# A change to a kernel

A Trainium2 kernel in Tile. Each change is traced through the code before it is run; then its result is given, and at the end why.

## The inputs

From the reference program:

~~~python
D_MODEL = 1024
BATCH = 1
SEQ = 512
DEPTH = 1
DEC_BATCH = 1
DEC_SEQ = 256
PAST_LEN = 128
N_HEADS = 8
QK_NOPE = 64
QK_ROPE = 32
V_HEAD = 64
Q_LORA = 384
KV_LORA = 256
ATTN_WIDTH = N_HEADS * V_HEAD
ROPE_THETA = 10000.0
Q_BLOCK = 128
ATTN_SCALE = (QK_NOPE + QK_ROPE) ** -0.5
CONV_CH = D_MODEL - ATTN_WIDTH
CONV_K = 31
CONV_PAD = (CONV_K - 1) // 2
IN_WIDTH = Q_LORA + KV_LORA + QK_ROPE + 2 * CONV_CH
MIX_WIDTH = ATTN_WIDTH + CONV_CH
D_FF = -(-8 * D_MODEL // (3 * 256)) * 256
EPS = 1e-6
kernel_name = "hymba_mla_conformer_encoder"
_first_inputs = setup_inputs
_narrow_inputs = setup_inputs
~~~

The reference program's inputs, by name, type and shape:

~~~text
x_prompt: float32 [1, 512, 1024]
x_sample: float32 [1, 256, 1024]
norm1_g: float32 [1, 1024]
w_in: float32 [1, 1024, 1696]
q_norm_g: float32 [1, 384]
w_uq: float32 [1, 384, 768]
kv_norm_g: float32 [1, 256]
w_ukv: float32 [1, 256, 1024]
dw_w: float32 [1, 31, 512]
dw_b: float32 [1, 512]
conv_ln_g: float32 [1, 512]
conv_ln_b: float32 [1, 512]
attn_out_g: float32 [1, 512]
conv_out_g: float32 [1, 512]
w_out: float32 [1, 1024, 1024]
norm2_g: float32 [1, 1024]
w_gate: float32 [1, 1024, 2816]
w_up: float32 [1, 1024, 2816]
w_down: float32 [1, 2816, 1024]
final_g: float32 [1024]
~~~

## The kernel

This version passes the check below. Parts that the changes do not touch are left out, as marked.

~~~python
import math
from contextlib import ExitStack
import numpy as np
import concourse.bass as bass
import concourse.tile as tile
from concourse import mybir
from concourse.masks import make_identity
from concourse._compat import with_exitstack
F32 = mybir.dt.float32
F32R = mybir.dt.float32r
BF16 = mybir.dt.bfloat16
AF = mybir.ActivationFunctionType
ALU = mybir.AluOpType
AX = mybir.AxisListType
PSUM = bass.MemoryType.PSUM
D = 1024
S0, S1 = 512, 256
T = S0 + S1
NB = T // 128
H, DN, DR, DV = 8, 64, 32, 64
DQ = DN + DR
QL, KL = 384, 256
CC = 512
KW = 31
PAD = 15
FF = 2816
NF = FF // 128
EPS = 1e-6
SCALE = DQ ** -0.5
C_G1, C_QG, C_KG, C_DW, C_DB, C_LG, C_LB, C_OG, C_COS, C_SIN = 0, 8, 11, 13, 137, 141, 145, 149, 157, 253
C_N = 349
RATE = {"A": 0.6, "B": 1.4, "C": 0.5, "D": 1.0, "S": 1.0, "F": 1.2}
SAMPLE_RATE = 0.2
TAPW = 4
# ... lines 35 to 51 left out
):
    nc = tc.nc
    ACT, DVE, POOL, PE = nc.scalar, nc.vector, nc.gpsimd, nc.tensor
    def pool(name, bufs=1, side="left", space=None, reuse="pool"):
        if space is None:
            cm = tc.tile_pool(name=name, bufs=bufs, side=side, reuse_waits=reuse)
        else:
            cm = tc.tile_pool(name=name, bufs=bufs, space=space, side=side, reuse_waits=reuse)
        es = ExitStack()
        p = es.enter_context(cm)
        return p, es.close
    cpool = ctx.enter_context(tc.tile_pool(name="cpool", bufs=1))
    small = ctx.enter_context(tc.tile_pool(name="small", bufs=4))
    stg = ctx.enter_context(tc.tile_pool(name="stg", bufs=4))
    arena = ctx.enter_context(tc.tile_pool(name="arena", bufs=1))
    dram = ctx.enter_context(tc.tile_pool(name="dram", bufs=1, space=bass.MemoryType.DRAM))
    NSA = 4608
    uid = [0]
    def nm(s):
        uid[0] += 1
        return f"{s}_{uid[0]}"
    def region(tag, cols, dtype):
        return arena.tile([128, cols], dtype, tag=tag, name=nm(tag))
    ra_ = region("ra", 12288, F32R)
    sas = [region(f"sa{i}", NSA, F32R) for i in range(2)]
    def load(src, cols):
        t = stg.tile([128, 1024], F32, tag="st", name=nm("st"))
        nc.sync.dma_start(t[:, :cols], src)
        return t
    last_act = [None]
    def split(dst_hi, dst_lo, src, scale=None):
        if scale is None:
            last_act[0] = ACT.copy(dst_hi, src)
            DVE.tensor_sub(dst_lo, src, dst_hi.bitcast(F32))
        else:
            ACT.activation(dst_hi, src, AF.Copy, scale=scale)
            DVE.scalar_tensor_tensor(dst_lo, src, scale, dst_hi.bitcast(F32), ALU.mult, ALU.subtract)
    def wsplit(wp, src, cols, scales=None):
        t = load(src, cols)
        hi, lo = wp(cols), wp(cols)
        if scales is None:
            split(hi, lo, t[:, :cols])
        else:
            n = cols // len(scales)
            for i, sc in enumerate(scales):
                sl = slice(i * n, (i + 1) * n)
                split(hi[:, sl], lo[:, sl], t[:, sl], sc)
        return hi, lo
    ident = cpool.tile([128, 128], F32, name="ident")
    make_identity(nc, ident)
    ones = cpool.tile([128, 128], F32, name="ones")
    DVE.memset(ones, 1.0)
    mhalf = cpool.tile([128, 8], F32, name="mhalf")
    DVE.memset(mhalf, -0.5)
    g1 = cpool.tile([128, 8], F32, name="g1")
    nc.scalar.dma_start(g1, cst[:, C_G1 : C_G1 + 8])
    c = cpool.tile([128, C_N], F32, name="c")
    r1 = cpool.tile([128, NB], F32, name="r1")
    r1sq = cpool.tile([128, NB], F32, name="r1sq")
    rsum = cpool.tile([128, NB, H], F32, name="rsum")
    asum = cpool.tile([128, NB, H], F32, name="asum")
    ngmx = cpool.tile([128, NB, H], F32, name="ngmx")
    fq = cpool.tile([128, NB], F32, name="fq")
    fms = cpool.tile([128, 2 * NB], F32, name="fms")
    def rpow(ms, scale, n, tag):
        v = small.tile([128, n], F32, tag=tag + "v", name=nm("v"))
        POOL.tensor_scalar(v, ms, scale, EPS, ALU.mult, ALU.add)
        r = small.tile([128, n], F32, tag=tag + "r", name=nm("r"))
        POOL.tensor_tensor(r, v, mhalf[:, :n], op=ALU.pow)
        return r
    SEQ = ((0, S0), (S0, S1))
    SB = ((0, 4), (4, 2))
    def rtiles(parts=128):
        at = {(0, 0): 0, (0, 1): 4096, (1, 0): 8192, (1, 1): 10240}
        return [
            [
                ra_[:parts, at[s, w] : at[s, w] + 8 * SEQ[s][1]].rearrange("p (k n) -> p k n", k=8)
                for w in range(2)
            ]
            for s in range(2)
        ]
    def sa(off, cols):
        i = off // NSA
        return sas[i][:, off - i * NSA : off - i * NSA + cols]
# ... lines 136 to 140 left out
    def wab(cols=1024):
        i = wturn[0] % 12
        wturn[0] += 1
        if i < 8:
            return sa(i // 4 * NSA + i % 4 * 1024, cols)
        return wab2.tile([128, cols], F32R, tag="w", name=nm("w"))
# ... lines 147 to 149 left out
    acc = [[accp.tile([128, n], F32, tag=f"acc{s}{i}", name=f"acc{s}{i}") for i in range(4)] for s, (_, n) in enumerate(SEQ)]
    u = [
        [up.tile([128, n + 2 * PAD], F32, tag=f"u{s}", name=f"u{s}{i}", bufs=4) for i in range(4)]
# ... lines 153 to 159 left out
    def conv_chunk(i, j):
        return wsplit(wab, wconv[i, j], 1024)
    ss = small.tile([128, NB], F32, tag="ss", name="ss")
    xr = [xrp.tile([128, D], F32, tag="xr", name=nm("xr"), bufs=2) for _ in range(NB)]
# ... lines 164 to 166 left out
    slab = [
        [acc[s][k // 2] if k % 2 else u[s][k // 2][:, PAD : PAD + n] for s, (_, n) in enumerate(SEQ)]
        for k in range(8)
    ]
    t0 = stg.tile([128, 1024], F32, tag="st", name=nm("st"))
    for k in range(8):
# ... lines 173 to 177 left out
        for s, (o, n) in enumerate(SEQ):
            (nc.scalar if k == 0 else nc.sync).dma_start(slab[k][s], xT[:, k, o : o + n])
        if k == 5:
            nc.sync.dma_start(c, cst)
# ... lines 182 to 191 left out
    rb = ta.tile([128, T], F32, name="rb")
    def build_rb():
        v1 = small.tile([128, NB], F32, tag="v1", name="v1")
        DVE.tensor_scalar(v1, ss, 1.0, EPS, ALU.mult, ALU.add)
        POOL.tensor_tensor(r1, v1, mhalf[:, :NB], op=ALU.pow)
        DVE.tensor_mul(r1sq, r1, r1)
        pr = [psA.tile([128, 512], F32, tag="p", name=nm("prb")) for _ in range(2)]
        for b in range(NB):
            dg = ta.tile([128, 128], F32, tag="dg", name=nm("dg"), bufs=3)
            DVE.tensor_scalar_mul(dg, ident, r1[:, b : b + 1])
            PE.matmul(pr[b // 4][:, (b % 4) * 128 : (b % 4 + 1) * 128], ones, dg, start=True, stop=True)
        for s, (o, n) in enumerate(SEQ):
            ACT.activation(rb[:, o : o + n], pr[s][:, :n], AF.Copy, scale=0.5)
    def conv_taps(i, s):
        w = lambda j: c[:, C_DW + i * KW + j : C_DW + i * KW + j + 1]
        n = SEQ[s][1]
        a, us = acc[s][i], u[s][i]
        ACT.activation(a, us[:, :n], AF.Identity, bias=c[:, C_DB + i : C_DB + i + 1], scale=w(0))
        for j in range(1, KW):
            yield n / 512, lambda j=j: DVE.scalar_tensor_tensor(a, us[:, j : j + n], w(j), a, ALU.mult, ALU.add)
    taps = [[], []]
    def next_tap(s):
        while taps[s]:
            g = taps[s].pop(0)
            nxt = next(g, None)
            if nxt is not None:
                taps[s].insert(min(TAPW - 1, len(taps[s])), g)
                return nxt
        return None
    pace = {"rate": 0.0, "due": 0.0, "s": SAMPLE_RATE}
    def tap_some(t):
        pace["due"] += t * (pace["rate"] if taps[0] else pace["rate"] * pace["s"])
        while pace["due"] > 0:
            nxt = next_tap(0) or next_tap(1)
            if nxt is None:
                pace["due"] = 0.0
                return
            cost, issue = nxt
            pace["due"] -= cost
            issue()
    def tap_all(s):
        while True:
            nxt = next_tap(s)
            if nxt is None:
                return
            nxt[1]()
    def pinned(ins):
        if pin[0]:
            tc.keep_in_program_order(ins)
    pin = [False]
    def mm(out, lhsT, rhs, start, stop):
        pinned(PE.matmul(out, lhsT, rhs, start=start, stop=stop))
        n = rhs.shape[-1]
        tap_some(n / 2400 * (4 if rhs.dtype == F32 else 1))
    pcs = {}
    pace["rate"] = RATE["A"]
    def glu(i):
        for s, (o, n) in enumerate(SEQ):
            t1 = ta.tile([128, 512], F32, tag="t1", name=nm("t1"), bufs=2)
            t2 = ta.tile([128, 512], F32, tag="t2", name=nm("t2"), bufs=2)
            DVE.tensor_mul(t1[:, :n], pcs[i][1][s], rb[:, o : o + n])
            ACT.activation(t1[:, :n], t1[:, :n], AF.Tanh)
            DVE.tensor_mul(t2[:, :n], pcs[i][0][s], rb[:, o : o + n])
            DVE.scalar_tensor_tensor(
                u[s][i][:, PAD : PAD + n], t1[:, :n], 1.0, t2[:, :n], ALU.add, ALU.mult
            )
            taps[s].append(conv_taps(i, s))
    WTN = [960] * 4 + [768] * 2
    wt_ch = []
    def wt_load():
        j = len(wt_ch)
        wt_ch.append(wsplit(wab, wtm[:, j * 960 : j * 960 + WTN[j]], WTN[j]))
    for i in range(4):
        pp = [psA.tile([128, 512], F32, tag="p", name=nm("pc")) for _ in range(3)]
        ps = [[pp[0], pp[2][:, :256]], [pp[1], pp[2][:, 256:]]]
        for k in range(8):
            hi, lo = wc[i, k // 4]
            if i == 1 and k == 6:
                build_rb()
                glu(0)
            if 0 < i < 3 and k % 4 == 3:
                wc[i + 1, k // 4] = conv_chunk(i + 1, k // 4)
            if i == 3 and k in (1, 3, 5, 6, 7):
                wt_load()
            if i > 1 and k == 1:
                glu(i - 1)
            for ag in range(2):
                o = (k % 4) * 256 + ag * 128
                for wt, w in ((hi, 0), (hi, 1), (lo, 0)):
                    for s in range(2):
                        mm(
                            ps[ag][s], wt[:, o : o + 128], hT[s][w][:, k, :],
                            start=(k == 0 and wt is hi and w == 0 and (s == 0 or ag == 0)),
                            stop=(k == 7 and wt is lo and (s == 0 or ag == 1)),
                        )
        pcs[i] = ps
# ... lines 288 to 291 left out
    def ring(p):
        return lambda cols: p.tile([128, cols], F32R, tag="w", name=nm("w"))
# ... lines 294 to 296 left out
    def wkv_load():
        kk = len(wkv)
        wkv.append(wsplit(ring(wkvp), wukv[:, kk, :], 1024, [c[:, C_KG + kk : C_KG + kk + 1]]))
    cq = [[cTp.tile([128, 3, n], F32R, name=f"cq{s}{w}") for w in range(2)] for s, (_, n) in enumerate(SEQ)]
    ck = [[cTp.tile([128, 2, n], F32R, name=f"ck{s}{w}") for w in range(2)] for s, (_, n) in enumerate(SEQ)]
    krope = cTp.tile([128, NB, DQ], F32, name="krope")
    POOL.memset(krope[:, :, :DN], 0.0)
    def rope(dst, src, b, n, tp):
        cs = c[:, None, C_COS + b * 16 : C_COS + (b + 1) * 16].to_broadcast([128, 2 * n, 16])
        sn = c[:, None, C_SIN + b * 16 : C_SIN + (b + 1) * 16].to_broadcast([128, 2 * n, 16])
        if tp is None:
            t_ = stg.tile([128, 1024], F32, tag="st", name=nm("st"))
# ... lines 309 to 312 left out
        else:
            tcs = tp.tile([128, n, 2, 16], F32, tag=f"rc{n}", name=nm("rc"), bufs=2)
            tsn = tp.tile([128, n, 2, 16], F32, tag=f"rs{n}", name=nm("rs"), bufs=2)
# ... lines 316 to 324 left out
    def loc(b):
        s = b // 4
        return s, slice((b % 4) * 128, (b % 4 + 1) * 128)
    def tm_mm(b, hook=None):
        pq = psA.tile([128, 512], F32, tag="p", name=nm("pq"))
        pt = psA.tile([128, 512], F32, tag="p", name=nm("pt"))
        s, bs = loc(b)
        for k in range(8):
            if k == 1 and hook:
                hook()
            jq, oq = cqw[k]
            jt, ot = tlw[k]
            for x, w in ((0, 0), (0, 1), (1, 0)):
                st, sp = (k == 0 and x == 0 and w == 0), (k == 7 and x == 1)
                ht = hT[s][x][:, k, bs]
                mm(pq[:, :QL], ht, wt_ch[jq][w][:, oq : oq + QL], start=st, stop=sp)
                mm(pt[:, :288], ht, wt_ch[jt][w][:, ot : ot + 288], start=st, stop=sp)
        ms = small.tile([128, 2], F32, tag="ms", name=nm("ms"))
        scr = tb_.tile([128, QL], BF16, tag="scr", name=nm("scr"), bufs=1)
        zq = tb_.tile([128, QL], F32, tag="zq", name=nm("zq"), bufs=2)
        zk = tb_.tile([128, KL], F32, tag="zk", name=nm("zk"), bufs=2)
        kr = tb_.tile([128, DR], F32, tag="kr", name=nm("kr"), bufs=2)
# ... lines 347 to 351 left out
        fk = small.tile([128, 1], F32, tag="fk", name=nm("fk"))
# ... lines 353 to 357 left out
    def tm_tr(b):
        zq, zk = zs.pop(b)
        s, bs = loc(b)
        p1 = psA.tile([128, 512], F32, tag="p", name=nm("ptq"))
        p2 = psA.tile([128, 512], F32, tag="p", name=nm("ptk"))
        for k in range(2):
            PE.transpose(p2[:, k * 128 : (k + 1) * 128], zk[:, k * 128 : (k + 1) * 128], ident)
        for k in range(3):
            PE.transpose(p1[:, k * 128 : (k + 1) * 128], zq[:, k * 128 : (k + 1) * 128], ident)
        split(ck[s][0][:, :, bs], ck[s][1][:, :, bs], p2[:, :256].rearrange("p (k n) -> p k n", k=2))
        split(cq[s][0][:, :, bs], cq[s][1][:, :, bs], p1[:, :384].rearrange("p (k n) -> p k n", k=3))
    for b in range(NB):
        tm_mm(b, (lambda: glu(3)) if b == 0 else None)
        if b == 0:
            ta_close()
# ... lines 373 to 379 left out
    def kr_up(s):
        b0, nb = SB[s]
        n = SEQ[s][1]
        pk = psA.tile([128, 512], F32, tag="p", name=nm("pkr"))
        for b in range(nb):
            PE.transpose(pk[:DQ, b * 128 : (b + 1) * 128], krope[:, b0 + b, :], ident)
        kh, kl = kT[s][0][DN:DQ], kT[s][1][DN:DQ]
        ACT.copy(kh[:, 0, :], pk[DN:DQ, :n])
        DVE.tensor_sub(kl[:, 0, :], pk[DN:DQ, :n], kh[:, 0, :].bitcast(F32))
    def kr_copy(s, h):
        if h < H:
            for t in kT[s]:
                ACT.copy(t[DN:DQ, h, :], t[DN:DQ, 0, :].bitcast(F32))
    def q_up(b):
        s, bs = loc(b)
        pp = [psA.tile([128, 512], F32, tag="p", name=nm("pqu")) for _ in range(2)]
        for kk in range(3):
            for x, w in ((0, 0), (0, 1), (1, 0)):
                for n in range(2):
                    mm(
                        pp[n][:, :384], cq[s][x][:, kk, bs], wq[kk][w][:, n * 384 : (n + 1) * 384],
                        start=(kk == 0 and x == 0 and w == 0), stop=(kk == 2 and x == 1),
                    )
        for n in range(2):
            ACT.activation(qt[b][:, n * 384 : (n + 1) * 384], pp[n][:, :384], AF.Copy, scale=fq[:, b : b + 1])
        if b >= 4:
            q_rope(b)
    def q_rope(b):
        qr = qt[b].rearrange("p (h d) -> p h d", h=H)[:, :, DN:]
        rope(qr, qr, b, H, None)
    def v_up(b):
        s, bs = loc(b)
        pv = psA.tile([128, 512], F32, tag="p", name=nm("pv"))
        for kk in range(2):
            for x, w in ((0, 0), (0, 1), (1, 0)):
                mm(
                    pv, ck[s][x][:, kk, bs], wkv[kk][w][:, 512:1024],
                    start=(kk == 0 and x == 0 and w == 0), stop=(kk == 1 and x == 1),
                )
        ACT.copy(vt[b], pv)
    def k_up(p, s):
        n = SEQ[s][1]
        pp = psA.tile([128, 512], F32, tag="p", name=nm("pku"))
        for kk in range(2):
            for w, x in ((0, 0), (0, 1), (1, 0)):
                mm(
                    pp[:, :n], wkv[kk][w][:, p * 128 : (p + 1) * 128], ck[s][x][:, kk, :],
                    start=(kk == 0 and w == 0 and x == 0), stop=(kk == 1 and w == 1),
                )
        hd = [(kT[s][0][:DN, 2 * p + j, :], kT[s][1][:DN, 2 * p + j, :], pp[j * DN : (j + 1) * DN, :n]) for j in range(2)]
        for hi, lo, src in hd:
            ACT.copy(hi, src)
        for hi, lo, src in hd:
            DVE.tensor_sub(lo, src, hi.bitcast(F32))
    for p in range(4):
        k_up(p, 0)
    wab_close()
    vp, v_close = pool("vp", side="right")
    qturn = [0]
    def wqt(cols):
        qturn[0] += 1
        return sa(4608 + (qturn[0] - 1) * 768, cols)
    vt = [vp.tile([128, H * DV], F32, tag=f"v{b}", name=f"vt{b}") for b in range(NB)]
    sas[0] = region("sa0", NSA, F32)
    qt = [sa(b * 768, 768) for b in range(NB)]
    wq = [wsplit(wqt, wuq[:, kk, :], 768, [c[:, C_QG + kk : C_QG + kk + 1]]) for kk in range(3)]
    for b in range(4):
        v_up(b)
        if b == 1:
            tm_tr(NB - 1)
    kr_up(0)
    q_up(0)
    for p in range(4):
        k_up(p, 1)
    kr_up(1)
    for b in (4, 5):
        v_up(b)
    for j, b in enumerate((4, 5, 1, 2, 3)):
        q_up(b)
        for h in (2 * j + 1, 2 * j + 2):
            kr_copy(1, h)
    wkvp_close()
    tb_close()
    cT_close()
    psA_close()
    pace["rate"] = RATE["D"]
    atp, at_close = pool("atp", reuse="tile")
    tmp, tmp_close = pool("tmp", reuse="tile")
    dp, dp_close = pool("dp", reuse="tile")
    xp, xp_close = pool("xp", side="right")
    psD, psD_close = pool("psD", space=PSUM, reuse="tile")
    psX, psX_close = pool("psX", space=PSUM, side="right", reuse="tile")
    TAGS = {
        "s": [(psD, "s", 1), (psX, "sx", 2), (psX, "sx", 2)],
        "t": [(psD, "t", 1), (psX, "tx", 1)],
        "o": [(psD, "o", 1)],
        "l": [(psD, "l", 1), (psX, "lx", 1)],
    }
    turn = {"s": 0, "t": 0, "o": 0, "l": 0}
    def pst(kind, name):
        ch = TAGS[kind]
        p, tag, bufs = ch[turn[kind] % len(ch)]
        turn[kind] += 1
        return p.tile([128, 512], F32, tag=tag, name=nm(name), bufs=bufs)
    attnT = [atp.tile([128, 4, n], F32, name=f"attnT{s}") for s, (_, n) in enumerate(SEQ)]
    rc = cpool.tile([128, NB], F32, name="rc")
    ra = cpool.tile([128, NB], F32, name="ra")
    def acc_cols(s, i, b=None):
        return acc[s][i] if b is None else acc[s][i][:, b * 128 : (b + 1) * 128]
    cz = {}
    def conv_ln(b):
        s = b // 4
        pt = pst("l", "pcl")
        for i in range(4):
            pinned(PE.transpose(pt[:, i * 128 : (i + 1) * 128], acc_cols(s, i, b % 4), ident))
        bst = small.tile([128, 6], F32, tag="bst", name=nm("bst"))
        mv = small.tile([128, 2], F32, tag="mv", name=nm("mv"))
        DVE.bn_stats(bst, pt)
        DVE.bn_aggr(mv, bst)
        rs = rpow(mv[:, 1:2], 1.0, 1, "ln")
        nmr = small.tile([128, 1], F32, tag="nmr", name=nm("nmr"))
        POOL.tensor_scalar(nmr, mv[:, 0:1], rs, -1.0, ALU.mult, ALU.mult)
        z = up.tile([128, CC], F32, tag="u0", name=nm("z"), bufs=4)
        ACT.activation(z, pt, AF.Identity, bias=nmr, scale=rs)
        cz[b] = z
    prcs = {}
    def conv_act1(s, i):
        b0, nb = SB[s]
        n = SEQ[s][1]
        pt = pst("l", "pca")
        for b in range(nb):
            pinned(PE.transpose(pt[:, b * 128 : (b + 1) * 128], cz[b0 + b][:, i * 128 : (i + 1) * 128], ident))
        if s == 0:
            yt = tmp.tile([128, 512], F32, tag="th", name=nm("yt"), bufs=3)
            th = tmp.tile([128, 512], F32, tag="th", name=nm("th"), bufs=3)
        else:
            h = slice(i % 2 * 256, i % 2 * 256 + 256)
            if i == 0:
                prcs["y"] = tmp.tile([128, 512], F32, tag="th", name=nm("yt"), bufs=3)
            if i % 2 == 0:
                prcs["h"] = tmp.tile([128, 512], F32, tag="th", name=nm("th"), bufs=3)
            yt, th = prcs["y"][:, h], prcs["h"][:, h]
        g, bb = c[:, C_LG + i : C_LG + i + 1], c[:, C_LB + i : C_LB + i + 1]
        ACT.activation(yt[:, :n], pt[:, :n], AF.Identity, bias=bb, scale=g)
        ACT.activation(th[:, :n], yt[:, :n], AF.Tanh, scale=0.5)
        d = acc_cols(s, i)
        DVE.scalar_tensor_tensor(d, th[:, :n], 1.0, yt[:, :n], ALU.add, ALU.mult)
        ACT.activation(th[:, :n], d, AF.Square, scale=0.5 * CC ** -0.5)
        prcs[s, i] = th
    def conv_act2(s, i):
        b0, nb = SB[s]
        if i == 0:
            prcs[s] = pst("o", "prc")
        pr, th = prcs[s], prcs.pop((s, i))
        for b in range(nb):
            mm(
                pr[:, 2 * b : 2 * b + 2], th[:, b * 128 : (b + 1) * 128], ones[:, :2],
                start=(i == 0 and b == 0), stop=(i == 3 and b == nb - 1),
            )
        if i < 3:
            return
        v = small.tile([128, 4], F32, tag="rcv", name=nm("rcv"))
        DVE.tensor_scalar(
            v[:, :nb], pr[:, : 2 * nb].rearrange("p (b two) -> p b two", two=2)[:, :, 0],
            1.0, EPS, ALU.mult, ALU.add,
        )
        bs = slice(b0, b0 + nb)
        POOL.tensor_tensor(rc[:, bs], v[:, :nb], mhalf[:, :nb], op=ALU.pow)
        POOL.tensor_scalar(rc[:, bs], rc[:, bs], 0.5, None, ALU.mult)
    zat = {}
    def attn_norm(b):
        attn_norm1(b)
        attn_norm2(b)
    def attn_norm1(b):
        s, bs = loc(b)
        pt = pst("l", "pan")
        for i in range(4):
            pinned(PE.transpose(pt[:, i * 128 : (i + 1) * 128], attnT[s][:, i, bs], ident))
        zat[b] = z = up.tile([128, CC], F32, tag="u0", name=nm("z"), bufs=4)
        DVE.tensor_mul(
            z.rearrange("p (h d) -> p h d", h=H),
            pt.rearrange("p (h d) -> p h d", h=H),
            rsum[:, b, :].unsqueeze(2).to_broadcast([128, H, DV]),
        )
    def attn_norm2(b):
        s, bs = loc(b)
        z = zat.pop(b)
        p2 = pst("l", "pcb")
        for i in range(4):
            pinned(PE.transpose(p2[:, i * 128 : (i + 1) * 128], z[:, i * 128 : (i + 1) * 128], ident))
        split(mT[s][0][:, :4, bs], mT[s][1][:, :4, bs], p2.rearrange("p (k n) -> p k n", k=4))
        ms = small.tile([128, 1], F32, tag="cms", name=nm("cms"))
        th = tmp.tile([128, CC], F32, tag="th", name=nm("th"), bufs=3)
        ACT.activation(th, z, AF.Square, scale=CC ** -0.5, accum_out=ms)
        v = small.tile([128, 1], F32, tag="crv", name=nm("v"))
        POOL.tensor_scalar(v, ms, 1.0, EPS, ALU.mult, ALU.add)
        POOL.tensor_tensor(ra[:, b : b + 1], v, mhalf[:, :1], op=ALU.pow)
    sas[1] = region("sa1", NSA, F32)
    PT_ = [sa(NSA + i * 512, 512) for i in (8,)]
    PT_ += [dp.tile([128, 512], F32, tag=f"PT{i}", name=f"PT{i}") for i in range(7)]
    ptile = [0]
    def pt_tile():
        ptile[0] += 1
        return PT_[(ptile[0] - 1) % 8]
    units = [(1, (2 * p, 2 * p + 1)) for p in range(H // 2)] + [(0, (h,)) for h in range(H)]
    qTs, Ps, PTs = {}, {}, {}
    pturn = [0]
    def st_q(un):
        s, hs = units[un]
        b0, nb = SB[s]
        pt = pst("t", "ptq")
        for j, h in enumerate(hs):
            for b in range(nb):
                o = (j * nb + b) * 128
                PE.transpose(pt[:DQ, o : o + 128], qt[b0 + b][:, h * DQ : (h + 1) * DQ], ident)
        qh = dp.tile([DQ, 512], F32R, tag="qh", name=nm("qh"), bufs=2)
        ql = dp.tile([DQ, 512], F32R, tag="ql", name=nm("ql"), bufs=2)
        split(qh, ql, pt[:DQ, :])
        qTs[un] = qh, ql
    def st_s(un):
        s, hs = units[un]
        b0, nb = SB[s]
        n = SEQ[s][1]
        m = len(hs)
        qh, ql = qTs.pop(un)
        Ps[un] = []
        for b in range(nb):
            ps = pst("s", "pss")
            P = sa(NSA + (pturn[0] % 8) * 512, 512)
            pturn[0] += 1
            for j, h in enumerate(hs):
                q_ = slice((j * nb + b) * 128, (j * nb + b + 1) * 128)
                js = slice(j * n, (j + 1) * n)
                kh, kl = kT[s][0][:, h, :], kT[s][1][:, h, :]
                mm(ps[:, js], qh[:, q_], kh, start=True, stop=False)
                mm(ps[:, js], qh[:, q_], kl, start=False, stop=False)
                mm(ps[:, js], ql[:, q_], kh, start=False, stop=True)
            mx = ngmx[:, b0 + b, hs[0] : hs[0] + m]
            DVE.tensor_reduce(mx, ps.rearrange("p (j n) -> p j n", j=m), AX.X, ALU.max, negate=True)
            for j, h in enumerate(hs):
                js = slice(j * n, (j + 1) * n)
                ACT.activation(
                    P[:, js], ps[:, js], AF.Exp,
                    bias=ngmx[:, b0 + b, h : h + 1], accum_out=asum[:, b0 + b, h : h + 1],
                )
            Ps[un].append(P)
    def st_t(un):
        s, hs = units[un]
        nb = SB[s][1]
        n = SEQ[s][1]
        P = Ps.pop(un)
        PTs[un] = []
        for kt in range(nb):
            pt = pst("t", "ptp")
            for j in range(len(hs)):
                for b in range(nb):
                    o = (j * nb + b) * 128
                    PE.transpose(pt[:, o : o + 128], P[b][:, j * n + kt * 128 : j * n + (kt + 1) * 128], ident)
            PT = pt_tile()
            ACT.copy(PT, pt)
            PTs[un].append(PT)
    def st_v(un):
        s, hs = units[un]
        b0, nb = SB[s]
        n = SEQ[s][1]
        p = hs[-1] // 2
        po = pst("o", "po")
        for kt in range(nb):
            for j in range(2):
                h = 2 * p + j
                PT = PTs[un - 1 + j][kt] if s == 0 else PTs[un][kt][:, j * n : (j + 1) * n]
                mm(
                    po[j * DV : (j + 1) * DV, :n], vt[b0 + kt][:, h * DV : (h + 1) * DV], PT,
                    start=(kt == 0), stop=(kt == nb - 1),
                )
        ACT.copy(attnT[s][:, p, :], po[:, :n])
    def unit_step(i):
        if i < 4:
            kr_copy(0, 2 * i + 1)
            kr_copy(0, 2 * i + 2)
        if i + 1 < len(units):
            st_q(i + 1)
        if i < len(units):
            st_s(i)
        if i >= 1:
            st_t(i - 1)
            s, hs = units[i - 1]
            if hs[-1] % 2 == 1:
                st_v(i - 1)
            if hs[-1] == H - 1:
                bs = slice(SB[s][0], SB[s][0] + SB[s][1])
                DVE.reciprocal(rsum[:, bs, :], asum[:, bs, :])
    x1 = {}
    xall = xp.tile([128, NB * D], F32, name="xall")
    def load_x(b):
        x1[b] = xall[:, b * D : (b + 1) * D]
        nc.sync.dma_start(x1[b], xtok[b * 128 : (b + 1) * 128, :])
    def mtiles(off):
        return [
            [
                ra_[:, off[s] + w * 4 * n : off[s] + (w + 1) * 4 * n].rearrange("p (k n) -> p k n", k=4)
                for w in range(2)
            ]
            for s, (_, n) in enumerate(SEQ)
        ]
    mT = mtiles((0, 4096))
    cvT = mtiles((8192, 6144))
    def conv_split(s):
        for k in range(4):
            split(cvT[s][0][:, k, :], cvT[s][1][:, k, :], acc[s][k])
    def og(k):
        return c[:, C_OG + k : C_OG + k + 1]
    def conv_w(o):
        sas[o] = region(f"sa{o}", NSA, F32R)
        at = iter([o * 4608 + i * 1024 for i in range(4)])
        return [wsplit(lambda cols: sa(next(at), cols), wout[o, kp], 1024, [og(2 * kp), og(2 * kp + 1)]) for kp in (2, 3)]
    def out_mm(p, b, t, w):
        s, bs = loc(b)
        for k in range(4):
            wk = w(k)
            for x, y_ in ((0, 0), (0, 1), (1, 0)):
                mm(p, t[s][x][:, k, bs], wk[y_], start=(k == 0 and x == 0 and y_ == 0), stop=(k == 3 and x == 1))
    def out_add(p, b, o, f):
        xs = x1[b][:, o * 512 : (o + 1) * 512]
        DVE.scalar_tensor_tensor(xs, p, f[:, b : b + 1], xs, ALU.mult, ALU.add)
    def out_conv(b, o, wc_, p):
        def w(k):
            return [t[:, (k % 2) * 512 : (k % 2 + 1) * 512] for t in wc_[k // 2]]
        out_mm(p, b, cvT, w)
        out_add(p, b, o, rc)
    def oc(b, o):
        out_conv(b, o, wc1 if o else wc0, pst("s", "pe"))
    st_q(0)
    for i in range(len(units) + 1):
        unit_step(i)
        if i < 3:
            pin[0] = True
            for b in (2 * i, 2 * i + 1) if i < 2 else ():
                q_rope(b)
            pin[0] = False
        if i == LN0:
            tap_all(0)
            pace["s"] = 1.0
            pin[0] = True
            conv_ln(0)
            conv_ln(1)
            pin[0] = False
        elif i == LN0 + 1:
            conv_ln(2)
            conv_ln(3)
        elif i == LN0 + 2:
            for k in range(4):
                conv_act1(0, k)
                conv_act2(0, k)
            for b in range(NB):
                load_x(b)
        elif i == LN0 + 4:
            attn_norm(4)
            attn_norm(5)
            conv_split(0)
        elif i == LN0 + 7:
            wc0 = conv_w(0)
    oc(0, 0)
    oc(1, 0)
    wc1 = conv_w(1)
    pin[0] = True
    TAGS["l"] += TAGS["t"]
    TAGS["s"].append(TAGS["o"][0])
    attn_norm1(0)
    attn_norm1(1)
    oc(2, 0)
    attn_norm2(0)
    attn_norm2(1)
    attn_norm1(2)
    attn_norm1(3)
    oc(3, 0)
    attn_norm2(2)
    attn_norm2(3)
    TAGS["s"].pop()
    oc(0, 1)
    tap_all(1)
    oc(1, 1)
    conv_ln(4)
    conv_ln(5)
    oc(2, 1)
    for k in range(4):
        conv_act1(1, k)
    oc(3, 1)
    for k in range(4):
        conv_act2(1, k)
    conv_split(1)
    psX_close()
    psD_close()
    ps8, ps8_close = pool("ps8", space=PSUM, reuse="tile")
    def in_turn(tiles):
        at = [0]
        def take(*_):
            at[0] += 1
            return tiles[(at[0] - 1) % len(tiles)]
        return take
    bank = in_turn([ps8.tile([128, 512], F32, tag=f"g{i}", name=f"bank{i}") for i in range(8)])
    for b in (4, 5):
        out_conv(b, 0, wc0, bank("pe"))
        out_conv(b, 1, wc1, bank("pe"))
    dp_close()
    tmp_close()
    at_close()
    u_close()
    acc_close()
    rawp, raw_close = pool("rawp", reuse="tile")
    wp2, wp2_close = pool("wp2", side="right", reuse="tile")
    et, et_close = pool("et", side="right", reuse="tile")
    g2 = et.tile([128, D], F32, tag="g2", name="g2")
    nc.sync.dma_start(g2, rows[0:1, :].to_broadcast([128, D]))
    HT = 384
    def blk(t, i):
        return t[:, i * 1536 : (i + 1) * 1536].rearrange("p (k n) -> p k n", k=4)
    wxp, wx_close = pool("wxp", reuse="tile")
    wring = in_turn([wp2.tile([128, 512], F32R, tag=f"w{i}", name=f"wr{i}") for i in range(16)])
    vring = in_turn(vt)
    sring = in_turn([stg.tile([128, 1024], F32, tag="st", name=f"sr{i}") for i in range(4)])
    def w2(cols=512):
        return wring()[:, :cols]
    def v_tile(cols=512):
        return vring()[:, :cols]
    def load_t(src, cols):
        t = sring()
        nc.sync.dma_start(t[:, :cols], src)
        return t
    raw = [[rawp.tile([128, 4, HT], F32, tag=f"b{i}{j}", name=f"b{i}{j}") for j in range(2)] for i in range(2)]
    B11, B21, B22 = [[blk(sas[(2 * i + w) // 3], (2 * i + w) % 3) for w in range(2)] for i in range(3)]
    T2, T4, T3, T1 = [[blk(ra_, 2 * i + w) for w in range(2)] for i in range(4)]
    parts = {(0, 0): B11, (1, 0): B21, (1, 1): B22}
    x1d = [dram.tile([128, D], F32, name=f"x1d{b}") for b in range(NB)]
    def attn_w(o):
        ws = []
        for kp in range(2):
            t = load_t(wout[o, kp], 1024)
            for i in range(2):
                hi, lo = w2(), w2()
                split(hi, lo, t[:, i * 512 : (i + 1) * 512], og(2 * kp + i))
                ws.append((hi, lo))
        return ws
    def out_attn(b, o, w):
        p = bank("pa")
        out_mm(p, b, mT, lambda k: w[k])
        out_add(p, b, o, ra)
    sqs = {}
    def x1_norm(b):
        ms = small.tile([128, 2], F32, tag="nms", name=nm("nms"))
        halves = [slice(q * 512, (q + 1) * 512) for q in range(2)]
        sqs[b] = sq = [v_tile() for q in range(2)]
        for q in range(2):
            junk = et.tile([128, 512], BF16, tag="jk", name=nm("jk"))
            ACT.activation(junk, x1[b][:, halves[q]], AF.Square, scale=1.0 / 32.0, accum_out=ms[:, q : q + 1])
            DVE.tensor_mul(sq[q], x1[b][:, halves[q]], g2[:, halves[q]])
        nc.sync.dma_start(x1d[b], x1[b])
        v = small.tile([128, 1], F32, tag="nmv", name=nm("nmv"))
        POOL.tensor_scalar(v, ms[:, 0:1], ms[:, 1:2], EPS, ALU.add, ALU.add)
        r = small.tile([128, 1], F32, tag="nmr2", name=nm("nmr2"))
        POOL.tensor_tensor(r, v, mhalf[:, :1], op=ALU.pow)
        DVE.tensor_scalar_mul(sq[1], sq[1], r)
        ACT.activation(sq[0], sq[0], AF.Copy, scale=r)
    def x1_turn(b):
        th, bs = b // 3, slice((b % 3) * 128, (b % 3 + 1) * 128)
        sq = sqs.pop(b)
        for q in range(2):
            pt = bank("pft")
            for k in range(4):
                pinned(PE.transpose(pt[:, k * 128 : (k + 1) * 128], sq[q][:, k * 128 : (k + 1) * 128], ident))
            src = pt.rearrange("p (k n) -> p k n", k=4)
            ACT.copy(raw[q][th][:, :, bs], src)
            if (q, th) in parts:
                h, l = parts[q, th]
                split(h[:, :, bs], l[:, :, bs], src)
    def t_blocks(i):
        bs = slice(i * 128, (i + 1) * 128)
        return bs, [raw[q][h][:, :, bs] for q, h in ((0, 0), (0, 1), (1, 0), (1, 1))]
    def t_sums(i):
        bs, (b11, b12, b21, b22) = t_blocks(i)
        t = v_tile().rearrange("p (k n) -> p k n", k=4)
        DVE.tensor_sub(t, b22, b12)
        split(T3[0][:, :, bs], T3[1][:, :, bs], t)
        DVE.tensor_sub(b12, b11, b12)
        split(T1[0][:, :, bs], T1[1][:, :, bs], b12)
        DVE.scalar_tensor_tensor(b22, b12, -1.0, b22, ALU.mult, ALU.subtract)
        DVE.tensor_add(b21, b22, b21)
    def t_split2(i):
        bs, (b11, b12, b21, b22) = t_blocks(i)
        split(T2[0][:, :, bs], T2[1][:, :, bs], b22)
        split(T4[0][:, :, bs], T4[1][:, :, bs], b21)
    x_pair = in_turn([xall[:, i * 768 : (i + 1) * 768].rearrange("p (t n) -> p t n", t=2) for i in range(8)])
    def wpair(src):
        hi, lo = w2(), w2()
        split(hi, lo, src)
        return hi, lo
    def prod(w, t, name):
        p = bank(name)[:, :HT]
        for k in range(4):
            ks = slice(k * 128, (k + 1) * 128)
            for i, j in ((0, 0), (0, 1), (1, 0)):
                mm(
                    p, w[i][:, ks], t[j][:, k, :],
                    start=(k == 0 and i == 0 and j == 0), stop=(k == 3 and i == 1),
                )
        return p
    KA, KB = slice(0, 512), slice(512, 1024)
    units_g = {}
    def g_m1(f, g, w=None):
        units_g[f] = A = x_pair()
        ACT.copy(A[:, 0, :], prod(w or wpair(g[:, KA]), B11, "m1"))
    def g_m2(f, g, w=None):
        m1, c11 = units_g[f][:, 0, :], units_g[f][:, 1, :]
        DVE.tensor_add(c11, prod(w or wpair(g[:, KB]), B21, "m2"), m1)
        ACT.activation(c11, c11, AF.Silu)
        if f < NFILL:
            nc.sync.dma_start(filld[f], units_g[f])
    def g_rest(f, g, u, m2):
        A = units_g[f]
        if f < NFILL:
            A = x_pair()
            nc.sync.dma_start(A, filld[f])
        m1, sg = A[:, 0, :], A[:, 1, :]
        Bt, Ct = x_pair(), x_pair()
        if f >= NP:
            At = x_pair()
            nc.sync.dma_start(At, actd[f - NP])
        v3, c22, v2, c12 = Bt[:, 0, :], Bt[:, 1, :], Ct[:, 0, :], Ct[:, 1, :]
        s1, s2, s3, s4 = [v_tile() for _ in range(4)]
        DVE.tensor_add(s1, u[:, KA], u[:, KB])
        DVE.tensor_add(s2, g[:, KA], s1)
        DVE.tensor_add(s3, g[:, KA], u[:, KA])
        DVE.tensor_add(s4, g[:, KB], s2)
        if f == 0:
            p5 = prod(wpair(s1), T1, "p5")
            p7 = prod(wpair(s3), T3, "p7")
            DVE.tensor_add(v2, prod(wpair(s2), T2, "p6"), m1)
        else:
            DVE.tensor_add(v2, prod(wpair(s2), T2, "p6"), m1)
            p5 = prod(wpair(s1), T1, "p5")
# ... lines 920 to 929 left out
        if f < NP:
# ... lines 931 to 934 left out
            nc.sync.dma_start(sumd[2][f], v2)
        else:
            i = f - NP
            a12, a22 = act1[:, i, 0, :], act1[:, i, 1, :]
# ... lines 939 to 947 left out
    NP = NF // 2
    NFILL = 8
    filld = [dram.tile([128, 2, HT], F32, name=f"filld{f}") for f in range(NFILL)]
    sumd = [[dram.tile([128, HT], F32, name=f"sumd{i}_{f}") for f in range(NP)] for i in range(4)]
    actd = [dram.tile([128, 2, HT], F32, name=f"actd{f}") for f in range(NP)]
    wa = [attn_w(o) for o in range(2)]
    wx = [wxp.tile([128, 512], F32R, name=f"wx{i}") for i in range(2)]
    def both(b):
        for o in range(2):
            out_attn(b, o, wa[o])
        x1_norm(b)
# ... lines 959 to 967 left out
    def gs_load(f):
        if f < NFILL:
            gs[f] = load_t(wgu[f, 0], 1024)
    def prep(f):
        if f < NFILL:
            gw[f] = [wpair(gs[f][:, ks]) for ks in (KA, KB)]
# ... lines 974 to 984 left out
    prep(1)
    behind = {0: lambda: t_sums(2), 1: lambda: t_sums(0), 2: lambda: t_split2(1), 3: lambda: t_split2(2), 4: lambda: t_split2(0)}
    for f in range(NFILL):
        gs_load(f + 3)
# ... lines 989 to 1000 left out
    act1 = kp_.tile([128, NP, 2, HT], F32, name="act1")
# ... lines 1002 to 1011 left out
    NQ = (NP + 1) // 2
    ADD, SUB = ALU.add, ALU.subtract
    def w_load(i, j, q):
        n = min(2, NP - 2 * q)
        t = sring().rearrange("p (f c) -> p f c", f=2)
        src = wdn[i * NP + 2 * q : i * NP + 2 * q + n, :, j * 512 : (j + 1) * 512]
        nc.sync.dma_start(t[:, :n, :], src.rearrange("f p c -> p f c"))
        return t
    def a_load(q, srcs, a=None):
        if a is None:
            a = aring()
        for f, i in pairs(q):
            nc.sync.dma_start(a[:, i, :], srcs[f])
        return a
    def pairs(q):
        return [(f, f - 2 * q) for f in range(2 * q, min(2 * q + 2, NP))]
    def h_mm(p, f, b, al, wl):
        for x, y_ in ((0, 0), (0, 1), (1, 0)):
            mm(
                p, al[x][:, b * 128 : (b + 1) * 128], wl[y_],
                start=(f == 0 and x == 0 and y_ == 0), stop=(f == NP - 1 and x == 1),
            )
    def h_one(ps, f, a, w):
        al = [w2(HT) for _ in range(2)]
        split(al[0], al[1], a)
        wl = wpair(w)
        for b in range(3):
            h_mm(ps[b], f, b, al, wl)
    def x_half(b, o):
        return x1[b][:, o * 512 : (o + 1) * 512]
    def h_add1(p, b, o, op=ADD):
        xs = x_half(b, o)
        DVE.tensor_tensor(xs, xs, p, op=op)
    def h_adds(ps, th, o, op=ADD):
        return [lambda b=b: h_add1(ps[b], 3 * th + b, o, op) for b in range(3)]
    def m_adds(ps):
        return [lambda b=b: DVE.tensor_add(ms_[b], ps[b], ms_[b]) for b in range(3)]
    def fins(th, o):
        return [lambda b=b: fin_half(b, o) for b in range(3 * th, 3 * th + 3)]
    def banks(name):
        return [bank(name) for _ in range(3)]
    def fin_half(b, o):
        xs = x_half(b, o)
        ACT.activation(junk_, xs, AF.Square, scale=1.0 / 32.0, accum_out=fms[:, 2 * b + o : 2 * b + o + 1])
        DVE.tensor_mul(xs, xs, fg[o])
        if o:
            fin_eps(b)
    fme = {}
    def fin_eps(b):
        fme[b] = small.tile([128, 1], F32, tag="fme", name=nm("fme"), bufs=NB)
        POOL.tensor_scalar(fme[b], fms[:, 2 * b + 1 : 2 * b + 2], 1.0, EPS, ALU.mult, ALU.add)
    def finish(b, last=None):
        r = small.tile([128, 1], F32, tag="fmr", name=nm("fmr"))
        v = small.tile([128, 1], F32, tag="fmv", name=nm("fmv"))
# ... lines 1066 to 1077 left out
        for o in range(2):
            xs = x_half(b, o)
            if o:
                DVE.tensor_scalar_mul(xs, xs, r)
            else:
                ACT.activation(xs, xs, AF.Copy, scale=r)
            nc.sync.dma_start(y[b * 128 : (b + 1) * 128, o * 512 : (o + 1) * 512], xs)
    NS = 2
# ... lines 1086 to 1095 left out
    for q in range(NQ):
        a = first[q][0] if q < NS else rest[q - NS]
        for f, i in pairs(q):
            h_one(ps, f, a[:, i, :], first[q][1][:, i, :] if q < NS else tw[f])
        if q == NS:
            for b in range(NB):
# ... lines 1102 to 1104 left out
    def m1_copy(ps):
        for b in range(3):
            ACT.copy(ms_[b], ps[b])
    m1_out = [lambda ps=ps: m1_copy(ps)] + h_adds(ms_, 0, 0)
    def product(name, row, sums, combine, out):
        ps = banks(name)
        for q in range(NQ):
            w = w_load(*row, q)
            a = a_load(q, sums) if sums else None
            for f, i in pairs(q):
                h_one(ps, f, a[:, i, :] if sums else act1[:, f, 1, :], combine(q, f, i, w[:, i, :]))
                if f >= 3:
                    for step in out[2 * f - 6 : 2 * f - 4]:
                        step()
        return ps
    def t1(q, f, i, w):
        if q < NS:
            if i == 0:
                first[q] = w_load(0, 0, q)
            DVE.tensor_sub(tw[f], first[q][:, i, :], w)
        else:
            DVE.tensor_sub(tw[f], tw[f], w)
        return tw[f]
    def t2(q, f, i, w):
        DVE.scalar_tensor_tensor(tw[f], tw[f], -1.0, w, ALU.mult, SUB)
        return tw[f]
    def t3(q, f, i, w):
        DVE.scalar_tensor_tensor(w, tw[f], -1.0, w, ALU.mult, SUB)
        return w
    def t4(q, f, i, w):
        DVE.tensor_add(w, tw[f], w)
        return w
    ps = product("p5", (0, 1), sumd[0], t1, m1_out)
    ps = product("p6", (1, 1), sumd[1], t2, h_adds(ps, 0, 1) + h_adds(ps, 1, 1))
    ps = product("p3", (1, 1), sumd[3], lambda q, f, i, w: w, m_adds(ps) + h_adds(ms_, 0, 1))
    ps = product("p7", (0, 0), sumd[2], t3, h_adds(ps, 0, 1) + fins(0, 1))
    ps = product("p4", (1, 0), None, t4, m_adds(ps) + h_adds(ms_, 1, 1) + fins(1, 1) + h_adds(ms_, 1, 0))
# ... lines 1142 to 1146 left out
    for q in range(NQ):
        w = w_load(1, 0, q)
        for f, i in pairs(q):
# ... lines 1150 to 1152 left out
            with tc.issue_after(behind_p4):
                split(wl[f][0], wl[f][1], w[:, i, :])
    pm = [bank("hd") for _ in range(4)]
    for f in range(NP):
        for b in range(2):
# ... lines 1158 to 1162 left out
    lms = small.tile([128, 1], F32, tag="lms", name="lms")
    for h in range(2):
# ... lines 1165 to 1174 left out
        ACT.activation(
            junk_[:, :256], xs, AF.Square, scale=1.0 / 32.0, accum_out=lms if h else fms[:, 4:5]
        )
        if h == 0:
# ... lines 1179 to 1186 left out
def _layout(v):
# ... lines 1188 to 1219 left out
    ang = pos[:, None] * inv[None, :]
    tb = lambda m: m.astype(f).reshape(NB, 128, 16).transpose(1, 0, 2).reshape(128, NB * 16)
    col = lambda g, n: g.reshape(n, 128).T
    dw = v["dw_w"][0].reshape(KW, 4, 128).transpose(2, 1, 0).reshape(128, 4 * KW)
    a["cst"] = np.concatenate(
# ... lines 1225 to 1241 left out
_NAMES = ["xT", "xtok", "wconv", "wtm", "wuq", "wukv", "wout", "wgu", "wdn", "cst", "rows"]
def kernel(**inputs):
# ... lines 1244 to 1247 left out
    args = [
        nc.dram_tensor(n, arrays[n].shape, mybir.dt.from_np(arrays[n].dtype), kind="ExternalInput").ap()
        for n in _NAMES
    ]
    out = nc.dram_tensor("y", (T, D), F32, kind="ExternalOutput").ap()
# ... lines 1253 to 1258 left out
~~~

## The check

Each version is built for the chip and then run in the instruction-level simulator with its race detector on. The run must end, and the outputs must be finite and agree with the reference within bounds. A version can fail by a data race, a semaphore race, a deadlock, NaN or inf, wrong values, a read of memory that it has not written, or a refusal by the build. The simulator fills memory that was never written with NaN and refuses most reads of bytes that still belong to an earlier tile. Tile gives a tile its slot at its first write; tiles of one tag take their slots in the order in which the code first writes them, while other ready work may be reordered; a deadlock over slots is found when the kernel is built.

## Change 1, to the kernel above

~~~diff
--- before.py
+++ after.py
@@ -525,19 +525,18 @@
         d = acc_cols(s, i)
         DVE.scalar_tensor_tensor(d, th[:, :n], 1.0, yt[:, :n], ALU.add, ALU.mult)
         ACT.activation(th[:, :n], d, AF.Square, scale=0.5 * CC ** -0.5)
-        prcs[s, i] = th
+        if i == 0:
+            prcs[s, 0] = th
+        else:
+            sq0 = prcs[s, 0][:, :n]
+            DVE.tensor_add(sq0, sq0, th[:, :n])
     def conv_act2(s, i):
-        b0, nb = SB[s]
-        if i == 0:
-            prcs[s] = pst("o", "prc")
-        pr, th = prcs[s], prcs.pop((s, i))
-        for b in range(nb):
-            mm(
-                pr[:, 2 * b : 2 * b + 2], th[:, b * 128 : (b + 1) * 128], ones[:, :2],
-                start=(i == 0 and b == 0), stop=(i == 3 and b == nb - 1),
-            )
         if i < 3:
             return
+        b0, nb = SB[s]
+        pr, th = pst("o", "prc"), prcs.pop((s, 0))
+        for b in range(nb):
+            mm(pr[:, 2 * b : 2 * b + 2], th[:, b * 128 : (b + 1) * 128], ones[:, :2], start=(b == 0), stop=(b == nb - 1))
         v = small.tile([128, 4], F32, tag="rcv", name=nm("rcv"))
         DVE.tensor_scalar(
             v[:, :nb], pr[:, : 2 * nb].rearrange("p (b two) -> p b two", two=2)[:, :, 0],
@@ -741,33 +740,35 @@
             wc0 = conv_w(0)
     oc(0, 0)
     oc(1, 0)
-    wc1 = conv_w(1)
     pin[0] = True
     TAGS["l"] += TAGS["t"]
     TAGS["s"].append(TAGS["o"][0])
     attn_norm1(0)
     attn_norm1(1)
+    wc1 = conv_w(1)
     oc(2, 0)
     attn_norm2(0)
     attn_norm2(1)
+    oc(3, 0)
+    tap_all(1)
+    TAGS["s"].pop()
+    oc(0, 1)
+    conv_ln(4)
+    conv_ln(5)
+    oc(1, 1)
     attn_norm1(2)
     attn_norm1(3)
-    oc(3, 0)
+    for k in range(4):
+        conv_act1(1, k)
+    oc(2, 1)
     attn_norm2(2)
     attn_norm2(3)
-    TAGS["s"].pop()
-    oc(0, 1)
-    tap_all(1)
-    oc(1, 1)
-    conv_ln(4)
-    conv_ln(5)
-    oc(2, 1)
-    for k in range(4):
-        conv_act1(1, k)
     oc(3, 1)
+    conv_split(1)
+    oc(4, 0)
     for k in range(4):
         conv_act2(1, k)
-    conv_split(1)
+    oc(4, 1)
     psX_close()
     psD_close()
     ps8, ps8_close = pool("ps8", space=PSUM, reuse="tile")
@@ -778,9 +779,8 @@
             return tiles[(at[0] - 1) % len(tiles)]
         return take
     bank = in_turn([ps8.tile([128, 512], F32, tag=f"g{i}", name=f"bank{i}") for i in range(8)])
-    for b in (4, 5):
-        out_conv(b, 0, wc0, bank("pe"))
-        out_conv(b, 1, wc1, bank("pe"))
+    out_conv(5, 0, wc0, bank("pe"))
+    out_conv(5, 1, wc1, bank("pe"))
     dp_close()
     tmp_close()
     at_close()
~~~

### Trace

1. The diff, hunk by hunk.
- `conv_act1`: for i=0 the square tile is kept as `prcs[s, 0]`. For i=1..3 a new `DVE.tensor_add(sq0, sq0, th[:, :n])` accumulates into it. Touches tag "th" (`tmp`, bufs=3).
- `conv_act2`: i<3 returns at once. At i=3 it takes one PSUM tile of kind "o", runs nb matmuls against `ones[:, :2]`, then writes `rc[:, bs]` on POOL.
- Tail order: `wc1 = conv_w(1)` moves after `attn_norm1(1)` (region "sa1"). `tap_all(1)` and `conv_ln(4/5)` move up; `attn_norm1(2/3)` and `attn_norm2(2/3)` move down (tags "u0", "th", PSUM "l"). `conv_split(1)` moves before the `conv_act2(1, k)` loop. `oc(4, 0)` is placed before that loop and `oc(4, 1)` after it, both with PSUM kind "s".
- The bank loop over b in (4, 5) shrinks to b=5, with both o.

2. The sum of squares. In the old form, four matmul groups added the channel blocks in PSUM; now DVE adds them first and one matmul sums over partitions. For s=0, n=512, `sq0` is the whole tile and the add is [128, 512] on both sides. For s=1, n=256, `th` is `prcs["h"][:, h]`: i=0 is columns 0:256 of the first h tile, i=1 is 256:512 of it, i=2 and i=3 are the halves of the second. `sq0 = prcs[1, 0][:, :256]` is always the first half, so i=1 adds two disjoint halves of one tile. Both operands are F32 in SBUF on all 128 partitions, legal for VectorE, and both start in partition 0, so the different-quadrant hang of the Trainium skill's VectorE page does not arise. Each is written by the ACT Square just before, under the same name. The sum is the same up to rounding.

3. PSUM flags of the new matmuls. s=0: b=0 start=True, b=3 stop=True, columns 0:2, 2:4, 4:6, 6:8 of one bank. The start at b=0 clears the bits of the whole bank; b=1..3 without start find clear bits and overwrite. The columns are disjoint, which is the idiom the Trainium skill's PSUM page gives for groups sharing a bank. s=1: b=0 and b=1, same pattern. `v` reads column 0 of each pair, and all of those are written. Numerically sound.

4. Does keeping `prcs[0, 0]` alive starve tag "th" with 3 slots? s=0: i=0 yt0 and th0 (th0 stays). i=1: yt1 takes the third slot, th1 takes yt0's once `d` of i=0 has been computed. i=2: yt2 needs a slot. yt1 is free after its `scalar_tensor_tensor`, th1 after its add. So yt2 and th2 take those two, and i=3 repeats. One held plus two live is exactly three. Slots come from a free pool, so the long-lived th0 does not sit in the path of yt2. It closes on that.

5. "th" for s=1: y, h0, h2 fill three slots during `conv_act1(1, 0..3)`. Then `attn_norm2(2)` and `attn_norm2(3)` each want a "th". y is released after the `d` of i=3 and h2 after the add of i=3; h0 stays until `conv_act2(1, 3)`. Two free slots serve two requests, neither waiting for h0.

6. Tag "u0" with bufs=4. z tiles of `attn_norm1(0/1)` end with `attn_norm2(0/1)`, ahead of `conv_ln(4)`. Then cz[4], cz[5] are held through `conv_act1(1, 3)`, and `attn_norm1(2)`, `attn_norm1(3)` bring the total to four live. The cz[0..3] of s=0 were last read in `conv_act1(0, 3)`, and z of `attn_norm(4/5)` ended in `attn_norm2`. Four fits four.

7. `conv_ln(4)` reads `acc[1]`, whose taps are all issued by `tap_all(1)`, now just after `oc(3, 0)` and before `conv_ln(4)`. `conv_act1(1, k)` then overwrites `acc[1][k]` with `d` after every `conv_ln` transpose, and `conv_split(1)` reads it after all four. Order holds for the values in `acc` and `cvT`.

8. `wc1` moved later: "sa1" is rewritten as F32R after the P tiles of the last unit have been read by the last `unit_step`. Its first use is `oc(0, 1)`, after the move. Nothing reads it earlier: `oc(2, 0)` and `oc(3, 0)` take `wc0`. Closed.

9. PSUM kinds. "s" has four entries between the append and the pop, serving `oc(2, 0)` and `oc(3, 0)`; the pop precedes `oc(0, 1)`. `conv_act2(1, 3)` takes "o" later, when any `oc` tile there has been drained by its `out_add`. `oc(4, 0)` and `oc(4, 1)` use psD/psX before `psX_close()`. No tile is held across another of its tag.

10. Operands of the moved `oc(4, 0)`. `oc` calls `out_conv(4, 0, wc0, ...)`. `cvT[1]` at `loc(4)` = s 1, columns 0:128 was written by `conv_split(1)` on the line before. `x1[4]` was filled by `load_x` in the `i == LN0 + 2` branch. The third operand: `out_add(p, b, o, rc)` issues `DVE.scalar_tensor_tensor(xs, p, f[:, b : b + 1], xs, ALU.mult, ALU.add)`, so it reads `rc[:, 4:5]`.

11. Who writes `rc[:, 4:5]`? `rc` is `cpool.tile([128, NB], ...)` with no memset. The only printed writers are the two POOL lines of `conv_act2`, on `bs = slice(b0, b0 + nb)`. The s=0 call writes 0:4. The s=1 call writes 4:6, and only at i=3, inside `for k in range(4): conv_act2(1, k)`. In the new text that loop comes after `oc(4, 0)`. Every line from the creation of `rc` to that point is printed, and none writes columns 4 or 5.

12. Could scheduling save it? Tile derives dependencies from the traced order. At the trace of `oc(4, 0)` no writer of column 4 exists, so no read-after-write edge is made; the later POOL write becomes a write-after-read behind that DVE read. On every schedule the DVE instruction reads column 4 unwritten. That edge also means no race here: the two are ordered, in the wrong direction.

13. What does it read? `rc` sits in `cpool`, open since the start with its own tag, so the bytes hold the simulator's NaN fill. The product would put NaN into `x1[4][:, 0:512]`, thence into the outputs of block 4. In the old order `out_conv(4, ...)` came after `conv_act2(1, 3)`. `oc(4, 1)` and block 5 still come after it and are sound.

14. Weighing. The squares, the flags, the slots and the moved weights all close. One fault is left, and it is certain: `oc(4, 0)` scales by `rc[:, 4:5]` before `conv_act2(1, 3)` writes it. The first event is the read of never-written memory; NaN in x1 (E) is its consequence and the second choice. Forecast: failure by a read of unwritten bytes.

Verdict before the run: it reads memory that it has not written, or goes out of bounds (chance of passing: 3 in 100).

### Result

The version read memory that it had not written, or went out of bounds.

~~~text
RuntimeError: Attempt to read data for sbuf tensor rc_1739 (id: 179) accessed memory that's uninitialized
~~~

## Trying a fix

Steps 10 to 12 found it: the message's `rc_1739` is `rc`, and `oc(4, 0)` reads columns 4:5 before `conv_act2(1, 3)` writes 4:6. The repair must put that writer first; moving only `oc(4, 0)` keeps the DVE sum and the rest of the order.

~~~diff
--- before.py
+++ after.py
@@ -766,7 +766,7 @@
     oc(3, 1)
     conv_split(1)
-    oc(4, 0)
     for k in range(4):
         conv_act2(1, k)
+    oc(4, 0)
     oc(4, 1)
     psX_close()
~~~

Both POOL writes of `rc[:, 4:6]` are now traced before any `out_add` of blocks 4 and 5, so Tile orders those reads after them. No tile is added. `prc` takes kind "o" and both `oc` calls take kind "s", so neither waits for the other's slot. The remaining risk is a fault hidden behind the first, most likely over the three "th" slots or the pinned PE order; the recount finds none. Chance of passing: 86 in 100.

The patched version passed the check.

The run confirms that `conv_act2(1, 3)` ahead of `oc(4, 0)` is enough in the simulator; the patched version was not run on a chip. The patch cures the fault. It gives up the change's placing of the `oc(4, 0)` matmuls ahead of the `conv_act2` ones, which are pinned in program order. `out_mm` does not read `rc`, so moving only the `out_add` behind the loop would be another place to mend.

## Why change 1 failed

A scalar operand such as `f[:, b : b + 1]` in `out_add` is a read like any other: Tile can make it wait only for a write that the code traces earlier. `rc` has no memset to cover the gap. Before the change the loop over b in (4, 5) called `out_conv` after every `conv_act2(1, k)`, and that order alone protected the add.

A chip would be harmed too (not run): the code orders the read before the write, so stale bytes would scale the product added into `x1[4][:, 0:512]`.

The trace in hindsight. The forecast was right. Step 11 decided it, by listing the writers of `rc` and placing columns 4:6 in `conv_act2(1, 3)`; step 12 showed that no schedule could save it. The failing version was built and ran as far as the read, so its slots do not deadlock; whether the values and orders of steps 2 to 9 are right it left open. The patched version keeps the merged squares, the later `conv_w(1)` and the rest of the reordered tail, and its pass supports those steps for the simulator. No second fault showed. One detail of step 2 is wrong: from i=2 on `sq0` was last written by the DVE add of the trip before, not by an ACT Square; that add is traced earlier, so Tile orders the next one after it.

To carry over. When a step is moved earlier, list every operand of each instruction in it, small per-partition scalars included, and find the line that writes that very column; it must still come before the read. Here the matmul operands were ready while the scale column was written only in the loop's last trip.
